# A change to a kernel

A Trainium2 kernel in raw Bass. Each change is traced through the code before it is run; then its result is given, and at the end why.

## The inputs

From the reference program:

~~~python
D_MODEL = 1024
BATCH = 1
SEQ = 512
DEPTH = 1
MEM_LEN = 256
HG_HEADS = 4
HG_KEY_DIM = 128
HG_VAL_DIM = 128
HG_KW = HG_HEADS * HG_KEY_DIM
HG_VW = HG_HEADS * HG_VAL_DIM
HG_CHUNK = 64
ATT_Q_HEADS = 8
ATT_KV_HEADS = 2
ATT_GROUP = ATT_Q_HEADS // ATT_KV_HEADS
ATT_HEAD_DIM = 64
ATT_QW = ATT_Q_HEADS * ATT_HEAD_DIM
ATT_KVW = ATT_KV_HEADS * ATT_HEAD_DIM
WINDOW = 128
ATT_BLOCK = 128
ROPE_THETA = 500000.0
ROT_DIM = ATT_HEAD_DIM // 4
MEM_HEADS = 4
MEM_HEAD_DIM = D_MODEL // MEM_HEADS
D_FF = 2816
CONV_WIDTH = 3
NORM_EPS = 1e-6
IN_SPLITS = (HG_KW, HG_KW, HG_KW, HG_VW, HG_VW, ATT_QW, ATT_KVW, ATT_KVW, D_MODEL, D_MODEL)
IN_COLS = sum(IN_SPLITS)
SPLIT_IDX = [int(c) for c in np.cumsum(IN_SPLITS)[:-1]]
DEPTH_2 = 2
N_EVEN = (DEPTH_2 + 1) // 2
N_ODD = DEPTH_2 // 2
POOL_WINDOWS = (2, 4, 8, 16)
POOL_GROUPS = len(POOL_WINDOWS)
POOL_DIM = D_MODEL // 2
POOL_GROUP_DIM = POOL_DIM // POOL_GROUPS
MLA_HEADS = 8
QK_NOPE_DIM = D_MODEL // 16
Q_BLOCK = 128
def setup_inputs(seed=0):
    out = dict(first_inputs(seed))
    for name, value in second_inputs(seed + 1).items():
        if name != "x":
            out[name + "_2"] = value
    return out
def setup_inputs(seed=0):
    import zlib
    import numpy as np
    out = dict(_drawn_inputs(seed))
    spreads = {}
    factors = {'norm_mix': 3.517,
     'hg_norm': 5.359,
     'attn_sink': 64.0,
     'norm_mem': 8.0,
     'norm_mem_kv': 8.0,
     'norm_ffn': 2.682,
     'conv_b': 7.71,
     'a_q_a_norm_2': 8.0,
     'a_kv_a_norm_2': 5.766,
     'a_q_head_norm_2': 8.0,
     'a_k_head_norm_2': 8.0,
     'ffn2_norm_2': 7.688,
     'a_pool_scale_2': 7.448}
    for name, (base, spread) in spreads.items():
        noise = np.random.default_rng([zlib.crc32(name.encode()), seed]).standard_normal(out[name].shape)
        drawn = base * np.exp(spread * noise) if base else spread * noise
        out[name] = __import__('jax').numpy.asarray(drawn.astype(out[name].dtype))
    for name, factor in factors.items():
        out[name] = (out[name] * factor).astype(out[name].dtype)
    return out
~~~

## The kernel

This version passes the check below. Parts that the changes do not touch are left out, as marked.

~~~python
from contextlib import ExitStack
import numpy as np
import concourse.bass as bass
from concourse import mybir
F32 = mybir.dt.float32
F32R = mybir.dt.float32r
U8 = mybir.dt.uint8
I32 = mybir.dt.int32
ALU = mybir.AluOpType
ACT = mybir.ActivationFunctionType
AX = mybir.AxisListType
P = 128
S = 512
D = 1024
# ... lines 15 to 17 left out
FT = FF // P
# ... lines 19 to 23 left out
MEM_HEADS, MEM_D = 4, 256
MLA_HEADS, MLA_NOPE, MLA_ROPE, MLA_V = 8, 64, 32, 64
MLA_QK = MLA_NOPE + MLA_ROPE
# ... lines 27 to 42 left out
C0, T0 = {}, {}
_c = _t = 0
for _name, _n, _m in PHASES:
    C0[_name], T0[_name] = _c, _t
# ... lines 47 to 53 left out
for _name, _n in [("norm_mix", 8), ("norm_mem", 8), ("norm_mem_kv", 8), ("norm_ffn", 8), ("final_norm", 8),
                  ("ffn1_0", 8), ("ffn1_1", 8), ("mix_0", 8), ("mix_1", 8), ("ffn2_0", 8), ("ffn2_1", 8),
                  ("hg_norm", 4), ("conv_b", 22), ("conv_w0", 22), ("conv_w1", 22), ("conv_w2", 22),
                  ("q_a_norm", 3), ("kv_a_norm", 2), ("q_head", 1), ("k_head", 1), ("k_rope", 1), ("eps_qk", 1), ("pool_scale", 4),
                  ("cc_w0", 8), ("cc_w1", 8), ("cc_w2", 8), ("sink", 8), ("lb0", 8), ("lb1", 8),
                  ("inv_freq", 1), ("rot_sign", 1), ("eps", 1), ("eps_sq", 1), ("both", 8), ("root", 8)]:
    COL[_name] = _at
    _at += _n
NPAR = _at
# ... lines 63 to 69 stand in the diff
def row(tensor, i):
    if isinstance(i, int):
        return tensor[:, i, :]
# ... lines 73 to 77 left out
def free(ap, offset, dims):
    return bass.AP(tensor=ap.tensor, offset=ap.offset + offset, ap=[ap.ap[0]] + dims)
def build(nc, stream, x_in, mem_in, pos_in, par_in, const_in, out):
    ctx = ExitStack()
    with ctx:
        TILE = 4 * S
# ... lines 84 to 88 left out
        def place(name, offset, shape, dt=F32):
            return nc.alloc_sbuf_tensor_at(name, shape, dt, offset=offset)
        H_AT, XH_AT, XL_AT = take(KT * TILE), take(KT * TILE), take(KT * TILE)
        W_AT = [take(4 * CW) for _ in range(6)]
        HID = take(2 * FT * TILE)
        TMP = take(2 * 4 * (S + 8) + 2 * TILE)
# ... lines 95 to 112 left out
        ROPE = take(2 * TILE)
# ... lines 114 to 170 left out
        pm_hi = place("pm_hi", TMP, [P, 2, S], F32R)
        pm_lo = place("pm_lo", TMP + 2 * TILE, [P, 2, S], F32R)
        mo_hi = place("mo_hi", hid(28), [P, KT, S], F32R)
        mo_lo = place("mo_lo", hid(36), [P, KT, S], F32R)
        PAD = 8
        u_p = place("u_p", hid(0), [P, 4, PAD + S])
        lat = place("lat", hid(5), [P, 6, S])
        lat_hi = place("lat_hi", hid(11), [P, 5, S], F32R)
        lat_lo = place("lat_lo", hid(16), [P, 5, S], F32R)
        lat_q2 = place("lat_q2", hid(21), [P, 5, S])
        lat_r = place("lat_r", hid(29), [P, 2, S])
# ... lines 182 to 188 stand in the diff
        causal, twice, sel = pc2[:, 0:P], pc2[:, P:2 * P], pc2[:, 2 * P:2 * P + 224]
        rope = place("rope", ROPE, [P, S])
        ident_r, causal_r = place("ident_r", ROPE + TILE, [P, P], F32R), place("causal_r", ROPE + TILE + 4 * P, [P, P], F32R)
        cat_hi = [place("cat_hi0", hid(36), [P, 4, S], F32R), place("cat_hi1", hid(20), [P, 4, S], F32R)]
        cat_lo = [place("cat_lo0", hid(40), [P, 4, S], F32R), place("cat_lo1", hid(25), [P, 4, S], F32R)]
        q_h = place("q_h", XH_AT, [P, MLA_HEADS, S])
        k_h = place("k_h", XL_AT, [P, MLA_HEADS, S])
        hd_q = [place(f"hd_q{e}", hid(tile), [P, S]) for e, tile in enumerate((34, 35, 8, 9))]
        hd_r, rq = sq, rstd[:, 0:4 * MLA_HEADS]
# ... lines 198 to 207 left out
        ps = nc.alloc_psum_tensor("ps", [P, 8, S], F32)
# ... lines 209 to 211 left out
        hi_ready, lo_ready = sem("hi_ready"), sem("lo_ready")
        chunk_done = sem("chunk_done")
        acc_evac = sem("acc_evac")
# ... lines 215 to 247 left out
        rope2_landed, lat_sq, lat_stat, lat_std, lat_recip, lat_n, lat_hi_ready, lat_ready = (
            sem("rope2_landed"), sem("lat_sq"), sem("lat_stat"), sem("lat_std"), sem("lat_recip"), sem("lat_n"), sem("lat_hi_ready"), sem("lat_ready"))
        u_pad, pool_step, pl_hi_ready, pl_ready, mla_tile, cat0_hi, cat0_ready = (
            sem("u_pad"), sem("pool_step"), sem("pl_hi_ready"), sem("pl_ready"), sem("mla_tile"), sem("cat0_hi"), sem("cat0_ready"))
        mla_const, t5_ready, kr_sum, kr_copied = sem("mla_const"), sem("t5_ready"), sem("kr_sum"), sem("kr_copied")
        hd_sq, hd_stat, hd_std, hd_rstd = sem("hd_sq"), sem("hd_stat"), sem("hd_std"), sem("hd_rstd")
# ... lines 254 to 261 left out
        def pc(name, i, n=1):
            k = COL[name] + i
            return par[:, k:k + n] if isinstance(k, int) else par[:, bass.ds(k, n)]
        def cc(name, n):
            return const_in[:, CCOL[name]:CCOL[name] + n]
        UPS = {f"up{i}": i for i in range(5)}
        FOLLOWED = {
            "mix_out": "norm_mem", "mem_o": "norm_ffn", "down0": "both", "down1": "mix_0",
            "a_out": "ffn2_0", "down2": "ffn1_1", "down3": "mix_1", "c_out": "ffn2_1", "down4": None}
        SCALE = {"mix_out": 1.0, "mem_o": 1.0, "down0": 1.0, "down1": 0.5, "a_out": 1.0, "down2": 0.5, "down3": 0.5,
# ... lines 272 to 279 left out
        def mla_done(engine, i):
            if i in MLA_LAST:
                engine.wait_ge(chunk_done, C0["mla"] + MLA_LAST.index(i) + 1)
            else:
                engine.wait_ge(mla_tile, i + 1 - sum(m < i for m in MLA_LAST))
# ... lines 285 to 290 left out
        WINDOW_BANKS = [[2, 3, 4], [0, 1, 5]]
# ... lines 292 to 315 left out
        def _(sp):
            def load(c, slot):
                src = stream[c] if isinstance(c, int) else stream[bass.ds(c, 1)].rearrange("a p n -> p (a n)")
# ... lines 319 to 337 left out
        def _(act):
            def split_hi(c):
                n, reg = c
                if isinstance(reg, int) and n + reg >= CHUNKS:
                    return
                slot = n % 2
                act.wait_ge(landed[slot], reg * 8 + 16 * (n // 2 + slot))
                if n >= 2:
                    act.wait_ge(chunk_done, reg + (n - 1))
                act.activation(w_hi[slot][:, :], stage[slot][:, :], ACT.Copy).then_inc(hi_ready, 1)
# ... lines 348 to 350 left out
            def residual(name):
                r0, t0, c0 = XR0[name], T0[name], C0[name]
                gain = FOLLOWED[name]
                per = 6 if name.startswith("down") else 2
                def step(it):
                    for pair in range(2):
                        for k in range(per // 2):
                            split_hi((c0 + 2 + pair * (per // 2) + k, it * per))
                        for e in range(2):
                            m = 2 * pair + e
                            if gain:
                                act.wait_ge(acc_evac, it * 4 + t0 + m + 1)
                                act.activation(row(x_hi, it * 4 + m), row(h, it * 4 + m), ACT.Copy,
                                               scale=pc(gain, it * 4 + m)).then_inc(x_hi_ready, 1)
                            if name == "down0":
                                act.wait_ge(both_ss, past(it * 4 + m))
                                act.activation(sq_b[:, e, :], row(h, it * 4 + m), ACT.Square,
                                               scale=pc("root", it * 4 + m)).then_inc(both_sq, 1)
# ... lines 369 to 373 left out
            def up(name):
                c0, t0, f0, conv = C0[name], T0[name], FT * UPS[name], name == "up0"
# ... lines 376 to 483 left out
            def exponentials(v):
                j, p = v // 2, v % 2
                act.wait_ge(wa_max, 2 * v + 2)
                for n in range(BLK):
                    b, c = WINDOW_AT[n]
                    w = len(WINDOW_OF[n]) * P
                    act.activation(w_s[p][:, b, c:c + w], ps[:, WINDOW_BANKS[p][b], c:c + w], ACT.Exp,
                                   bias=small[:, 4 * p + n:4 * p + n + 1], accum_out=small[:, 8 + 4 * p + n:9 + 4 * p + n])
                act.activation(small[:, 16 + 4 * p:20 + 4 * p], small[:, 4 * p:4 * p + 4], ACT.Exp,
                               bias=pc("sink", j + 4 * p)).then_inc(wa_exp, 1)
            def turned(v):
                p = v % 2
                act.wait_ge(wa_turned, v + 1)
                act.activation(w_pT[p][:, 2, :], ps[:, WINDOW_BANKS[p][2], :], ACT.Copy).then_inc(wa_pT_act, 1)
            def out_hi(j):
                act.wait_ge(wa_back, j + 1)
                act.activation(att_hi[:, j, :], ps[:, 7, :], ACT.Copy).then_inc(wa_hi, 1)
# ... lines 501 to 504 left out
            act.activation(va[:, :, :], ps[:, 7, :].rearrange("p (a n) -> p a n", a=BLK), ACT.Copy).then_inc(va_ready, 1)
# ... lines 506 to 514 left out
            def mem_rounded(a, b):
                for k in range(a, b):
                    act.wait_ge(mem_n, k + 1)
                    act.activation(mem_hi[:, k, :], mem_t[:, k % 2, :], ACT.Copy).then_inc(mem_hi_ready, 1)
            c0 = C0["merge"]
            for j in range(4):
                split_hi((c0 + 2 + j, 0))
                for e in range(2):
                    act.wait_ge(mrg_sum, 2 * j + e + 1)
                    act.activation(mrg_hi[:, 2 * j + e, :], gates(j)[1][:, e, :], ACT.Copy).then_inc(mrg_hi_ready, 1)
# ... lines 525 to 528 left out
            act.activation(mem_r, ps[:, 5, 0:MEM], ACT.Sqrt, bias=pc("eps", 0), scale=1.0 / D).then_inc(mem_std, 1)
            mem_rounded(0, KT)
            residual("mix_out")
            def mem_chunks(name, to):
                c0, t0, n0 = C0[name], T0[name], 0 if name == "mem_k" else 4
                def step(it):
                    for j in range(2):
# ... lines 536 to 538 left out
                        act.activation(to(it * 2 + j), ps[:, b:b + 2, 0:MEM], ACT.Copy).then_inc(mem_kv, 1)
# ... lines 540 to 544 left out
            def q_rounded(u):
# ... lines 546 to 548 left out
                act.activation(qm_hi[u % 2][:, :, :], qm[:, :, :], ACT.Copy).then_inc(qm_hi_ready, 1)
            def exponentials(u):
                e = u % 2
                act.wait_ge(ma_max, u * 2 + 2)
                for n in range(BLK):
                    ins = act.activation(m_p[e][:, n, :], ps[:, 4 + n // 2, (n % 2) * MEM:(n % 2 + 1) * MEM], ACT.Exp,
                                         bias=small[:, 4 * e + n:4 * e + n + 1], scale=MEM_D ** -0.5,
# ... lines 556 to 569 left out
            for u in range(MEM_HEADS):
                more = u + 1 < MEM_HEADS
                act.wait_ge(ma_turned, u + 1)
                act.activation(pm_hi[:, :, :], ps[:, 6:8, :], ACT.Copy).then_inc(pm_hi_ready, 1)
# ... lines 574 to 578 left out
                act.activation(mo_hi[:, 2 * u:2 * u + 2, :], ps[:, 6:8, :], ACT.Copy).then_inc(ma_hi, 1)
                if more:
                    divided(u + 1)
                if u + 2 < MEM_HEADS:
                    split_hi((c0 + 4 + u, 0))
# ... lines 584 to 588 left out
            act.activation(both_sum, ps[:, 5, :], ACT.Sqrt, bias=pc("eps_sq", 0), scale=1.0 / D).then_inc(std_ready, 1)
            up("up1")
            stat(NS0["renorm"])
            residual("down1")
# ... lines 593 to 599 stand in the diff
            split_hi((c0 + 3, 0))
            act.wait_ge(rope2_landed, 48)
            act.activation(ident_r[:, :], ident, ACT.Copy).then_inc(mla_const, 1)
            act.activation(causal_r[:, :], causal, ACT.Copy).then_inc(mla_const, 1)
            split_hi((c0 + 4, 0))
            def head_square(i):
                mla_done(act, 8 + i)
                act.wait_ge(hd_stat, 2 + i // 4)
                act.activation(hd_q[i % 4][:, :], ps[:, (t0 + 8 + i) % 4, :], ACT.Square).then_inc(hd_sq, 1)
# ... lines 609 to 612 left out
            act.activation(hd_q[1][:, :], lat[:, 5, :], ACT.Square).then_inc(hd_sq, 1)
            for i in (1, 0):
                act.wait_ge(lat_stat, 2 - i)
# ... lines 616 to 624 stand in the diff
                if i == 3:
                    act.wait_ge(hd_stat, 1)
# ... lines 627 to 644 stand in the diff
            act.wait_ge(hd_stat, 4)
            act.wait_ge(hd_rsplit, 1)
            act.activation(hd_r[:, :], ps[:, 5, :], ACT.Sqrt, bias=pc("eps_qk", 0)).then_inc(hd_std, 1)
            split_hi((c0 + 8, 0))
            def exponentials(v):
                e = v % 2
                act.wait_ge(la_max, 2 * v + 2)
                for n in range(BLK):
                    b, c = CAUSAL_AT[n + 1]
                    w = (n + 1) * P
                    ins = act.activation(l_p[e][:, b, c:c + w], ps[:, 3 * e + b, c:c + w], ACT.Exp, bias=small[:, 4 * e + n:4 * e + n + 1],
                                         scale=rq[:, 8 * n + v:8 * n + v + 1], accum_out=small[:, 8 + 4 * e + n:9 + 4 * e + n])
                ins.then_inc(la_exp, 1)
            def turned(v):
                e = v % 2
                act.wait_ge(la_turned, v + 1)
                act.activation(l_pT[e][:, 1, :], ps[:, 3 * e + 1, :], ACT.Copy).then_inc(la_pT_act, 1)
            def out_hi(pair):
# ... lines 663 to 668 stand in the diff
                    exponentials(v + 1)
                if v >= 3 and v % 2:
                    out_hi(v // 2 - 1)
                if 1 <= v < 5:
                    act.activation(cat_hi[0][:, v - 1, :], u_p[:, v - 1, PAD:PAD + S], ACT.Copy).then_inc(cat0_hi, 1)
                if v == 5:
                    split_hi((c0 + 9, 0))
            out_hi(3)
            residual("a_out")
            stat(NS0["a_out"])
# ... lines 679 to 685 left out
            def conv_mix(it):
                for j in range(2):
                    for k in range(3):
                        split_hi((c0 + 2 + 3 * j + k, it * 6))
                    for e in range(2):
                        act.wait_ge(cz_ready, it * 4 + 2 * j + e + 1)
                        act.activation(row(cc_hi, it * 4 + 2 * j + e), cv[:, e, :], ACT.Copy).then_inc(cc_hi_ready, 1)
# ... lines 693 to 698 left out
        def _(dve):
            for at_start in (rec_ready, mo_ready, mrg_ready, f_ready):
                dve.sem_inc(at_start, 1)
            def split_lo(c):
                n, reg = c
                if isinstance(reg, int) and n + reg >= CHUNKS:
                    return
                slot = n % 2
                dve.wait_ge(hi_ready, reg + (n + 1))
                dve.tensor_tensor(w_lo[slot][:, :], stage[slot][:, :], w_hi[slot][:, :].bitcast(F32),
                                  ALU.subtract).then_inc(lo_ready, 1)
# ... lines 710 to 713 left out
            def residual(name):
                r0, t0, c0, n0 = XR0[name], T0[name], C0[name], N0[name]
                gain, scale = FOLLOWED[name], SCALE[name]
                per = 6 if name.startswith("down") else 2
                def step(it):
                    for pair in range(2):
# ... lines 720 to 724 left out
                        for e in range(2):
# ... lines 726 to 729 left out
                            dve.scalar_tensor_tensor(hm, ps[:, (t0 + m) % 4, :], scale, hm, ALU.mult, ALU.add).then_inc(acc_evac, 1)
                        split_lo((last + 2, it * per))
                        for e in range(2):
                            m = 2 * pair + e
                            if gain:
                                dve.wait_ge(x_hi_ready, it * 4 + (r0 + m + 1))
                                dve.scalar_tensor_tensor(row(x_lo, it * 4 + m), row(h, it * 4 + m), pc(gain, it * 4 + m),
                                                         row(x_hi, it * 4 + m).bitcast(F32), ALU.mult, ALU.subtract).then_inc(x_ready, 1)
# ... lines 738 to 742 left out
            def up(name):
                c0, t0, f0, conv = C0[name], T0[name], FT * UPS[name], name == "up0"
                def step(it):
                    dve.wait_ge(chunk_done, it * 2 + (c0 + 1))
                    for e in range(2):
                        dve.tensor_tensor(gate_b[:, e, 1:1 + S], ps[:, (t0 + e) % 4, :], rstd[:, :], ALU.mult).then_inc(acc_evac, 1)
                    split_lo((c0 + 2, it * 2))
                    dve.wait_ge(f_ready, past(it * 2 + f0))
                    if conv:
                        for e in range(2):
                            f = it * 2 + e
                            g = gate_b[:, e, :]
                            dve.wait_ge(acc_evac, it * 4 + (t0 + e + 1))
                            dve.tensor_scalar(up_b[:, e, :], g[:, 1:1 + S], pc("conv_w1", f), pc("conv_b", f), ALU.mult, ALU.add).then_inc(conv_step, 1)
                            dve.wait_ge(conv_step, it * 6 + 3 * e + 1)
                            dve.scalar_tensor_tensor(up_b[:, e, :], g[:, 0:S], pc("conv_w0", f), up_b[:, e, :], ALU.mult, ALU.add).then_inc(conv_step, 1)
                            dve.wait_ge(conv_step, it * 6 + 3 * e + 2)
                            dve.scalar_tensor_tensor(up_b[:, e, :], g[:, 2:2 + S], pc("conv_w2", f), up_b[:, e, :], ALU.mult, ALU.add).then_inc(conv_step, 1)
                    dve.wait_ge(chunk_done, it * 2 + (c0 + 2))
                    for e in range(2):
                        if conv:
                            dve.wait_ge(silu_ready, it * 2 + (f0 + e + 1))
                        dve.tensor_tensor(up_b[:, e, :], ps[:, (t0 + 2 + e) % 4, :], rstd[:, :], ALU.mult).then_inc(acc_evac, 1)
# ... lines 766 to 802 left out
            c0, t0 = C0["qf"], T0["qf"]
# ... lines 804 to 869 left out
            def ls_heads(it):
# ... lines 871 to 904 left out
                for level in range(9):
                    for e in range(2):
                        a_diag = free(A[e][:, :, :], 0, [[S + P, BLK], [1, P]])
                        bank = 4 + 2 * e + level % 2
# ... lines 909 to 991 left out
            t0 = T0["kv_a"]
# ... lines 993 to 1026 left out
            c0, t0 = C0["merge"], T0["merge"]
# ... lines 1028 to 1054 left out
            def mem_chunks(name, to, hi):
                c0, t0, n0 = C0[name], T0[name], 0 if name == "mem_k" else 4
# ... lines 1057 to 1069 left out
            def q_normed(u):
# ... lines 1071 to 1074 left out
                dve.tensor_tensor(qm[:, :, :], ps[:, b:b + 2, :], free(rstd[:, :], 0, [[0, 2], [1, S]]), ALU.mult).then_inc(acc_evac, 2)
            def q_rest(u):
                dve.wait_ge(acc_evac, t2 + 2 * u + 2)
                dve.wait_ge(qm_hi_ready, u + 1)
                dve.tensor_tensor(qm_lo[u % 2][:, :, :], qm[:, :, :], qm_hi[u % 2][:, :, :].bitcast(F32), ALU.subtract).then_inc(qm_ready, 1)
# ... lines 1080 to 1096 left out
            for u in range(MEM_HEADS):
# ... lines 1098 to 1101 left out
                dve.tensor_tensor(pm_lo[:, :, :], ps[:, 6:8, :], pm_hi[:, :, :].bitcast(F32), ALU.subtract).then_inc(ma_pT, 1)
# ... lines 1103 to 1107 left out
                for d in range(2):
                    dve.tensor_tensor(mo_lo[:, 2 * u + d, :], ps[:, 6 + d, :], mo_hi[:, 2 * u + d, :].bitcast(F32),
                                      ALU.subtract).then_inc(mo_ready, 1)
# ... lines 1111 to 1128 left out
            c0, t0 = C0["a_in"], T0["a_in"]
            def a_in(j, split=True):
                dve.wait_ge(chunk_done, c0 + j + 1)
                for e in range(2):
                    i = 2 * j + e
                    target = lat[:, i, :] if i < 6 else u_p[:, i - 6, PAD:PAD + S]
                    dve.tensor_tensor(target, ps[:, (t0 + i) % 4, :], rstd[:, :], ALU.mult).then_inc(acc_evac, 1)
# ... lines 1136 to 1139 left out
            dve.wait_ge(rope2_landed, 48)
            dve.wait_ge(acc_evac, t0 + 6)
            dve.scalar_tensor_tensor(t5[:, :], lat[:, 5, :], pc("k_rope", 0), rope[:, :], ALU.mult, ALU.mult).then_inc(t5_ready, 1)
# ... lines 1143 to 1146 left out
            def lat_rest(n, i):
                dve.wait_ge(lat_hi_ready, n + 1)
                dve.tensor_tensor(lat_lo[:, i, :], lat[:, i, :], lat_hi[:, i, :].bitcast(F32), ALU.subtract).then_inc(lat_ready, 1)
# ... lines 1150 to 1156 left out
            lat_rest(0, 3)
            lat_rest(1, 4)
            dve.wait_ge(lat_recip, 2)
# ... lines 1160 to 1167 stand in the diff
                    dve.wait_ge(hd_sq, 2 + i)
                elif 8 <= i < 16:
# ... lines 1170 to 1176 stand in the diff
                    ins = dve.tensor_copy(v_mla[:, i - 4, :], src)
                elif i < 16:
                    ins = dve.scalar_tensor_tensor(q_h[:, i - 8, :], src, pc("q_head", 0), rope[:, :], ALU.mult, ALU.mult)
                else:
                    ins = dve.tensor_scalar(u_p[:, i - 16, PAD:PAD + S], src, pc("pool_scale", i - 16), None, ALU.mult)
                ins.then_inc(acc_evac, 1)
# ... lines 1183 to 1213 stand in the diff
                return (small[:, 56 + 4 * e:60 + 4 * e], small[:, 4 * e:4 * e + 4], small[:, 8 + 4 * e:12 + 4 * e],
                        small[:, 24 + 4 * e:28 + 4 * e])
            def maxima(v):
                e = v % 2
                mx, nm, _, _ = cols(e)
                for bank, blocks in enumerate(SCORE_BANKS):
                    dve.wait_ge(la_scores, 3 * v + bank + 1)
# ... lines 1221 to 1224 left out
                if v == 0:
                    dve.wait_ge(hd_rstd, 2)
                dve.wait_ge(la_max, 2 * v + 1)
                dve.scalar_tensor_tensor(nm, mx, -1.0, free(rq, v, [[MLA_HEADS, BLK]]), ALU.mult, ALU.mult).then_inc(la_max, 1)
# ... lines 1229 to 1239 left out
            def out_divided(v):
# ... lines 1241 to 1244 left out
                dve.tensor_tensor(o_t[v // 2 % 2][:, :, half:half + MLA_V], ps[:, 6, :].rearrange("p (a n) -> p a n", a=BLK)[:, :, half:half + MLA_V],
                                  free(rd, 0, [[1, BLK], [0, MLA_V]]), ALU.mult).then_inc(la_ot, 1)
            def out_lo(pair):
                dve.wait_ge(la_hi, pair + 1)
                dve.tensor_tensor(cat_lo[1][:, pair, :], ps[:, 7, :], cat_hi[1][:, pair, :].bitcast(F32), ALU.subtract).then_inc(cat1_ready, 1)
            maxima(0)
            maxima(1)
# ... lines 1252 to 1257 stand in the diff
                if v:
                    out_divided(v - 1)
                if v == 3:
                    split_lo((C0["mla"] + 3, 0))
                if v + 2 < MLA_HEADS:
# ... lines 1263 to 1265 left out
                if v == 6:
                    split_lo((C0["mla"] + 4, 0))
            out_divided(MLA_HEADS - 1)
# ... lines 1269 to 1279 left out
            def conv_taps(it, j):
                for e in range(2):
# ... lines 1282 to 1284 left out
                    dve.tensor_scalar(y, u[:, 2:2 + S], pc("cc_w2", f), None, ALU.mult).then_inc(cv_step, 1)
                    dve.wait_ge(cv_step, it * 12 + (6 * j + 3 * e + 1))
                    dve.scalar_tensor_tensor(y, u[:, 1:1 + S], pc("cc_w1", f), y, ALU.mult, ALU.add).then_inc(cv_step, 1)
                    dve.wait_ge(cv_step, it * 12 + (6 * j + 3 * e + 2))
                    dve.scalar_tensor_tensor(y, u[:, 0:S], pc("cc_w0", f), y, ALU.mult, ALU.add).then_inc(cv_step, 1)
            def conv_mix(it):
                for j in range(2):
# ... lines 1292 to 1299 left out
                    for e in range(2):
                        f = it * 4 + 2 * j + e
                        dve.wait_ge(cc_hi_ready, it * 4 + 2 * j + e + 1)
                        dve.tensor_tensor(row(cc_lo, f), cv[:, e, :], row(cc_hi, f).bitcast(F32), ALU.subtract).then_inc(cc_ready, 1)
# ... lines 1304 to 1309 left out
        def _(pool):
# ... lines 1311 to 1336 left out
            def up(name):
                t0, f0 = T0[name], FT * UPS[name]
                def step(it):
                    for e in range(2):
                        pool.wait_ge(silu_ready, it * 2 + (f0 + e + 1))
                        pool.wait_ge(acc_evac, it * 4 + (t0 + 2 + e + 1))
# ... lines 1343 to 1383 left out
            for m in range(KT):
                pool.tensor_scalar(h[:, m, :], h[:, m, :], pc("final_norm", m), None, ALU.mult).then_inc(renormed, 1)
# ... lines 1386 to 1391 left out
            pool.wait_ge(chunk_done, C0["a_in"])
            pool.memset(u_p[:, :, 0:PAD], 0.0)
# ... lines 1394 to 1399 stand in the diff
                    return u_p[:, g, cut]
                n = slice(g.start, g.stop) if i % 2 else slice(g.start + 3, g.stop + 3)
                return win[:, n, cut]
            for i in range(4):
                if i:
                    pool.wait_ge(pool_step, i)
                g = slice(i, 4)
                pool.tensor_tensor(window(i + 1, g), window(i, g), window(i, g, 1 << i), ALU.add).then_inc(pool_step, 1)
# ... lines 1408 to 1420 stand in the diff
            up("up3")
            sums("down3")
# ... lines 1423 to 1437 left out
        def _(pe):
# ... lines 1439 to 1447 left out
            def begin(c, t, n, reg_c=0, reg_t=0):
                pe.wait_ge(lo_ready, reg_c + (c + 1))
# ... lines 1450 to 1475 left out
            def linear(name, x, ready=None, n=None, before=None, width=S):
                c0, t0 = C0[name], T0[name]
# ... lines 1478 to 1489 left out
            def down(name):
                c0, t0, f0 = C0[name], T0[name], FT * UPS["up" + name[4:]]
                def pair(j, it):
                    t = t0 + 2 * j
                    for i in range(3):
                        c = c0 + 3 * j + i
                        pe.wait_ge(lo_ready, it * 6 + (c + 1))
# ... lines 1497 to 1510 left out
            def first(c):
                for k in range(KT):
                    if c == 0:
                        pe.wait_ge(x_ready, k + 1)
                    if k % 2 == 0:
                        pe.wait_ge(lo_ready if k == 6 else first_lo, c + 1 if k == 6 else 3 * c + k // 2 + 1)
# ... lines 1517 to 1539 left out
            def ls_heads(it):
# ... lines 1541 to 1544 left out
                for level in range(LEVELS):
                    w = 1 << (level - 1) if level else 0
                    for e in range(2):
                        bank = 4 + 2 * e + level % 2
# ... lines 1549 to 1619 left out
            def scores(v):
# ... lines 1621 to 1631 left out
                for b, blocks in enumerate(WINDOW_ORDER):
                    bank = WINDOW_BANKS[p][b]
# ... lines 1634 to 1807 left out
            pe.wait_ge(rope2_landed, 48)
# ... lines 1809 to 1812 left out
            pe.matmul(ps[:, 4, :], sel[:, 0:P], hd_q[1][:, :], start=True, stop=False).then_inc(hd_stat, 1)
            def key_sums():
                pe.wait_ge(hd_sq, 5)
                for g in range(4):
                    mm = pe.matmul(ps[32 * g:32 * g + 32, 4, :], sel[:, P:P + 32], hd_q[KEY_SQUARE[g]][:, :], start=False, stop=True)
                mm.then_inc(hd_stat, 1)
# ... lines 1819 to 1834 stand in the diff
                    for k in range(2):
                        mm = products(ps[:, bank, :], w_at(chunk, k * S + i * P, P), (lat_hi[:, 3 + k, :], lat_lo[:, 3 + k, :]),
                                      k == 0, k == 1)
                elif i < 8:
                    b = i - 4
                    for k in range(2):
                        mm = products(ps[:, bank, :], (lat_hi[:, 3 + k, b * P:(b + 1) * P], lat_lo[:, 3 + k, b * P:(b + 1) * P]),
                                      w_at(chunk, 2 * S + k * S, S), k == 0, k == 1)
                elif i < 16:
                    if i == 8:
                        pe.wait_ge(lat_ready, 5)
                    for k in range(3):
                        mm = products(ps[:, bank, :], w_at(chunk, ((i - 8) % 5) * 3 * P + k * P, P), (lat_hi[:, k, :], lat_lo[:, k, :]),
                                      k == 0, k == 2)
                else:
                    pe.wait_ge(pl_ready, 4)
                    mm = products(ps[:, bank, :], w_at(chunk, 9 * P + (i - 16) * P, P), (pl_hi[:, i - 16, :], pl_lo[:, i - 16, :]), True, True)
                mm.then_inc(chunk_done if i in MLA_LAST else mla_tile, 1)
            def spread(v):
# ... lines 1854 to 1858 left out
                own = free(ident_r[:, :], 32 * (v // 2) + v % 2, [[0, P]])
                out_ap = ps[:, 6 + v % 2, :]
                pe.matmul(out_ap, own, hd_rhi[:, :], start=True, stop=False)
# ... lines 1862 to 1871 stand in the diff
                if i == 5:
# ... lines 1873 to 1882 stand in the diff
                mm = pe.transpose(ps[:, 6, n * P:(n + 1) * P], hd_r[:, n * P:(n + 1) * P], ident)
            mm.then_inc(rq_turned, 1)
            def scores(v):
                e = v % 2
                if v >= 2:
# ... lines 1888 to 1894 stand in the diff
                        w = (n + 1) * P
                        pe.matmul(ps[:, 3 * e + b, at_col:at_col + w], q_h[:, v, n * P:(n + 1) * P], k_h[:, v, 0:w], start=True, stop=False)
                        mm = pe.matmul(ps[:, 3 * e + b, at_col + n * P:at_col + w], ident_r[:, :], causal_r[:, :], start=False, stop=True)
# ... lines 1898 to 1908 left out
            def values(v):
                e = v % 2
                pe.wait_ge(la_pT, v + 1)
# ... lines 1912 to 1917 stand in the diff
                        at = at_col + (n - kb) * P
                        mm = pe.matmul(ps[:, 6, n * P + MLA_V * e:n * P + MLA_V * (e + 1)], l_pT[e][:, b, at:at + P],
# ... lines 1920 to 1928 left out
            def cat(k):
                return cat_hi[k // 4][:, k % 4, :], cat_lo[k // 4][:, k % 4, :]
# ... lines 1931 to 1938 stand in the diff
                    values(v - 1)
                if v == 6:
# ... lines 1941 to 1944 left out
                if v + 2 < MLA_HEADS:
# ... lines 1946 to 1948 left out
            values(MLA_HEADS - 1)
# ... lines 1950 to 1994 left out
def _stream(a):
# ... lines 1996 to 2010 left out
    for layer in range(2):
        out += _up(a["ffn1_w_gate_2"][layer], a["ffn1_w_up_2"][layer]) + _down(a["ffn1_w_down_2"][layer])
        if layer == 0:
            wi = a["a_w_in_2"][0]
            cut = POOL + Q_LORA + KV_LORA
            rope = np.zeros((D, P), np.float32)
# ... lines 2017 to 2033 left out
def _params(a):
    par = np.zeros((P, NPAR), np.float32)
    def put(name, cols):
        par[:cols.shape[0], COL[name]:COL[name] + cols.shape[1]] = cols
# ... lines 2038 to 2066 left out
def _constants():
    c = np.zeros((P, NCONST), np.float32)
    i, j = np.arange(P)[:, None], np.arange(P)[None, :]
    def put(name, a):
        c[:a.shape[0], CCOL[name]:CCOL[name] + a.shape[1]] = a
# ... lines 2072 to 2083 left out
    put("causal", np.where(j <= i, 0.0, NEG))
    put("twice", ((i >= MLA_NOPE) & (j >= MLA_NOPE) & (i % MLA_ROPE == j % MLA_ROPE)).astype(np.float32))
    sel = np.zeros((P, 224))
    for g in range(4):
        sel[MLA_NOPE:MLA_QK, 32 * g:32 * g + 2] = 1.0
    sel[:MLA_NOPE, P] = 1.0
    sel[MLA_NOPE:, P + 1] = 1.0
    sel[:MLA_QK, P + 32] = 1.0
    sel[:MLA_QK, P + 65] = 1.0
    put("sel", sel)
    freq = np.float32(10000.0) ** (-np.arange(0, MLA_ROPE, 2, dtype=np.float32) / np.float32(MLA_ROPE))
# ... lines 2095 to 2103 stand in the diff
    lv = np.arange(7)[None, :, None]
    return (((s >> lv) != (t >> lv)) & ((s >> (lv + 1)) == (t >> (lv + 1)))).astype(np.float32)
def kernel(**inputs):
# ... lines 2107 to 2109 left out
    arrays = {
        "stream": _stream(a),
        "x": np.ascontiguousarray(a["x"][0].T.reshape(KT, P, S).transpose(1, 0, 2)),
        "mem": np.ascontiguousarray(a["mem"][0].T.reshape(KT, P, MEM).transpose(1, 0, 2)),
# ... lines 2114 to 2124 left out
~~~

## The check

Each version is built for the chip and then run in the instruction-level simulator with its race detector on. The run must end, and the outputs must be finite and agree with the reference within bounds. A version can fail by a data race, a semaphore race, a deadlock, NaN or inf, wrong values, a read of memory that it has not written, or a refusal by the build. The simulator fills memory that was never written with NaN and refuses most reads of bytes that still belong to an earlier tile.

## Change 1, to the kernel above

~~~diff
--- before.py
+++ after.py
@@ -63,7 +63,7 @@
 CCOL = {}
 _at = 0
 for _name, _n in [("ident", P), ("ones", P), ("band", 384), ("perm1", P), ("causal", P), ("twice", P), ("sel", 224),
-                  ("rope", S), ("count", 4 * S), ("levels", 7 * P)]:
+                  ("rope", S), ("count", 4 * 16), ("levels", 7 * P)]:
     CCOL[_name] = _at
     _at += _n
 NCONST = _at
@@ -182,7 +182,7 @@
         pl_hi = place("pl_hi", hid(21), [P, 4, S], F32R)
         pl_lo = place("pl_lo", hid(25), [P, 4, S], F32R)
         win = place("win", hid(36), [P, 7, PAD + S])
-        cnt = place("cnt", TMP, [P, 4, S])
+        cnt = place("cnt", TMP, [P, 4, 16])
         v_mla = place("v_mla", hid(29), [P, BLK, MLA_HEADS * MLA_V])
         t5 = place("t5", hid(31), [P, S])
         pc2 = place("pc2", hid(33), [P, 2 * P + 224])
@@ -593,7 +593,7 @@
             act.wait_ge(chunk_done, C0["a_in"])
             act.dma_start(rope[:, :], cc("rope", S)).then_inc(rope2_landed, 16)
             act.dma_start(pc2[:, :], const_in[:, CCOL["causal"]:CCOL["causal"] + 2 * P + 224]).then_inc(rope2_landed, 16)
-            act.dma_start(cnt[:, :, :], cc("count", 4 * S).rearrange("p (a n) -> p a n", a=4)).then_inc(rope2_landed, 16)
+            act.dma_start(cnt[:, :, :], cc("count", 4 * 16).rearrange("p (a n) -> p a n", a=4)).then_inc(rope2_landed, 16)
             stat(NS0["down1"])
             c0, t0 = C0["a_in"], T0["mla"]
             split_hi((c0 + 2, 0))
@@ -616,9 +616,12 @@
                 act.activation(lat_r[:, i, :], ps[:, 5 + i, :], ACT.Sqrt, bias=pc("eps", 0),
                                scale=1.0 / (Q_LORA if i == 0 else KV_LORA)).then_inc(lat_std, 1)
             split_hi((c0 + 5, 0))
-            for n, i in enumerate((3, 4, 0, 1, 2)):
+            def lat_rounded(n, i):
                 act.wait_ge(lat_n, n + 1)
                 act.activation(lat_hi[:, i, :], lat[:, i, :], ACT.Copy).then_inc(lat_hi_ready, 1)
+            lat_rounded(0, 3)
+            lat_rounded(1, 4)
+            split_hi((c0 + 6, 0))
             for i in range(4):
                 mla_done(act, i)
                 src = ps[:, (t0 + i) % 4, :]
@@ -627,18 +630,21 @@
                 act.activation(hd_q[KEY_SQUARE[i]][:, :], src, ACT.Square)
                 act.activation(k_h[0:MLA_NOPE, 2 * i + 1, :], src[MLA_NOPE:2 * MLA_NOPE], ACT.Copy).then_inc(hd_sq, 1)
                 if i == 1:
-                    split_hi((c0 + 6, 0))
+                    for n in range(3):
+                        lat_rounded(2 + n, n)
             act.wait_ge(kr_sum, 1)
-            act.activation(k_h[MLA_NOPE:P, :, :], free(ps[MLA_NOPE:P, 5, :], 0, [[0, MLA_HEADS], [1, S]]), ACT.Copy).then_inc(kr_copied, 1)
-            act.wait_ge(hd_stat, 2)
-            act.activation(hd_r[:, :], ps[:, 4, :], ACT.Sqrt, bias=pc("eps", 0), scale=1.0 / MLA_QK).then_inc(hd_std, 1)
+            for e in range(2):
+                if e:
+                    act.wait_ge(hd_stat, 2)
+                    act.activation(hd_r[:, :], ps[:, 4, :], ACT.Sqrt, bias=pc("eps", 0), scale=1.0 / MLA_QK).then_inc(hd_std, 1)
+                act.activation(k_h[MLA_NOPE:P, 4 * e:4 * e + 4, :], free(ps[MLA_NOPE:P, 5, :], 0, [[0, 4], [1, S]]), ACT.Copy).then_inc(kr_copied, 1)
             split_hi((c0 + 7, 0))
             head_square(0)
             act.wait_ge(hd_rstd, 1)
             act.activation(hd_rhi[:, :], hd_r[:, :], ACT.Copy).then_inc(hd_rhi_ready, 1)
             for i in range(1, 8):
                 head_square(i)
-                if i == 6:
+                if i == 3:
                     for g in range(4):
                         act.wait_ge(pool_step, 8 + g + 1)
                         act.activation(pl_hi[:, g, :], u_p[:, g, PAD:PAD + S], ACT.Copy).then_inc(pl_hi_ready, 1)
@@ -663,6 +669,8 @@
                 act.wait_ge(la_back, pair + 1)
                 act.activation(cat_hi[1][:, pair, :], ps[:, 7, :], ACT.Copy).then_inc(la_hi, 1)
             exponentials(0)
+            mla_done(act, 18)
+            act.activation(u_p[:, 2, PAD:PAD + S], ps[:, 7, :], ACT.Copy, scale=pc("pool_scale", 2)).then_inc(acc_evac, 1)
             for v in range(MLA_HEADS):
                 turned(v)
                 if v + 1 < MLA_HEADS:
@@ -1160,8 +1168,7 @@
             for i in range(3):
                 lat_normed(2 + i, i)
             a_in(4, False)
-            for i in range(3):
-                lat_rest(2 + i, i)
+            split_lo((c0 + 6, 0))
             t0 = T0["mla"]
             def mla_evac(i):
                 if i < 4:
@@ -1170,7 +1177,7 @@
                     dve.wait_ge(hd_sq, i - 2)
                 else:
                     mla_done(dve, i)
-                src = ps[:, (t0 + i) % 4, :]
+                src = ps[:, (t0 + i) % 4 if i < 19 else 6, :]
                 if i < 4:
                     ins = dve.tensor_copy(k_h[0:MLA_NOPE, 2 * i, :], src[0:MLA_NOPE])
                 elif i < 8:
@@ -1183,31 +1190,37 @@
             def key_normed(v):
                 dve.wait_ge(la_spread, v + 1)
                 if v == 0:
-                    dve.wait_ge(kr_copied, 1)
+                    dve.wait_ge(kr_copied, 2)
                 dve.scalar_tensor_tensor(k_h[:, v, :], k_h[:, v, :], pc("k_head", 0), ps[:, 6 + v % 2, :], ALU.mult, ALU.mult).then_inc(la_norm, 1)
             for i in range(7):
                 mla_evac(i)
-                if i == 1:
-                    split_lo((c0 + 6, 0))
+                if i in (1, 2):
+                    for n in range(2 * i - 2, min(2 * i, 3)):
+                        lat_rest(2 + n, n)
             dve.wait_ge(hd_std, 1)
             dve.reciprocal(hd_r[:, :], hd_r[:, :]).then_inc(hd_rstd, 1)
             mla_evac(7)
-            split_lo((C0["mla"] + 2, 0))
-            mla_evac(8)
             dve.wait_ge(hd_rstd, 1)
             dve.wait_ge(hd_rhi_ready, 1)
             dve.tensor_tensor(hd_rlo[:, :], hd_r[:, :], hd_rhi[:, :].bitcast(F32), ALU.subtract).then_inc(hd_rsplit, 1)
+            mla_evac(8)
             mla_evac(9)
+            split_lo((C0["mla"] + 2, 0))
             for i in range(2, 8):
                 mla_evac(8 + i)
                 for v in SPREAD_AT[i]:
                     key_normed(v)
-                if i == 6:
+                if i == 2:
+                    dve.wait_ge(pool_step, 8)
+                    for g in range(4):
+                        u = u_p[:, g, PAD:PAD + S]
+                        dve.scalar_tensor_tensor(u, win[:, g if g % 2 == 0 else g + 3, PAD:PAD + S], 0.5 ** (g + 1), u, ALU.mult, ALU.subtract).then_inc(pool_step, 1)
+                if i == 4:
                     for g in range(4):
                         dve.wait_ge(pl_hi_ready, g + 1)
                         dve.tensor_tensor(pl_lo[:, g, :], u_p[:, g, PAD:PAD + S], pl_hi[:, g, :].bitcast(F32), ALU.subtract).then_inc(pl_ready, 1)
-            for i in range(16, 20):
-                mla_evac(i)
+            mla_evac(16)
+            mla_evac(17)
             dve.wait_ge(rq_turned, 1)
             dve.reciprocal(rq.rearrange("p (n m g) -> p n m g", n=BLK, m=2), free(ps[:, 6, :], 0, [[P, BLK], [1, 2], [32, 4]])).then_inc(hd_rstd, 1)
             def cols(e):
@@ -1252,6 +1265,8 @@
             for v in range(MLA_HEADS):
                 denominators(v)
                 turned(v)
+                if v == 0:
+                    mla_evac(19)
                 if 2 <= v < 6:
                     dve.wait_ge(cat0_hi, v - 1)
                     dve.tensor_tensor(cat_lo[0][:, v - 2, :], u_p[:, v - 2, PAD:PAD + S], cat_hi[0][:, v - 2, :].bitcast(F32), ALU.subtract).then_inc(cat0_ready, 1)
@@ -1394,6 +1409,7 @@
             pool.memset(win[:, :, 0:PAD], 0.0).then_inc(u_pad, 1)
             pool.wait_ge(u_pad, 1)
             pool.wait_ge(acc_evac, T0["a_in"] + 10)
+            pool.wait_ge(lo_ready, C0["mla"] + 2)
             def window(i, g, shift=0):
                 cut = slice(PAD - shift, PAD + S - shift)
                 if i == 0:
@@ -1408,13 +1424,8 @@
             pool.wait_ge(rope2_landed, 48)
             pool.wait_ge(pool_step, 4)
             for g in range(4):
-                b = window(g + 1, slice(g, g + 1))
+                b = window(g + 1, slice(g, g + 1))[:, :, 0:16]
                 pool.tensor_tensor(b, b, cnt[:, g:g + 1, :], ALU.mult).then_inc(pool_step, 1)
-            for g in range(4):
-                b = window(g + 1, slice(g, g + 1))
-                pool.wait_ge(pool_step, 4 + g + 1)
-                u = u_p[:, g:g + 1, PAD:PAD + S]
-                pool.tensor_tensor(u, b, u, ALU.subtract).then_inc(pool_step, 1)
             sums("a_out")
             up("up2")
             sums("down2")
@@ -1819,16 +1830,16 @@
             def query_sums(m):
                 pe.wait_ge(hd_sq, 9 + 4 * m)
                 if m == 0:
-                    pe.wait_ge(kr_copied, 1)
+                    pe.wait_ge(kr_copied, 2)
                 for g in range(4):
                     mm = pe.matmul(ps[32 * g:32 * g + 32, 5, :], sel[:, P + 32 + 32 * m:P + 64 + 32 * m], hd_q[g][:, :], start=(m == 0), stop=(m == 1))
                 mm.then_inc(hd_stat, 1)
             x_tiles(4, 4, KT)
-            c, t = C0["mla"], T0["mla"]
             def mla_out(i):
+                c, t = C0["mla"], T0["mla"]
                 chunk = c + sum(i > m for m in MLA_LAST)
                 begin(chunk, t + i, 1)
-                bank = (t + i) % 4
+                bank = (t + i) % 4 if i < 18 else 25 - i
                 if i < 4:
                     if i == 0:
                         pe.wait_ge(lat_ready, 2)
@@ -1862,10 +1873,10 @@
                 pe.matmul(out_ap, own, hd_rlo[:, :], start=False, stop=True).then_inc(la_spread, 1)
             for i in range(2):
                 mla_out(i)
-            for i in range(2, 6):
+            for i in range(2, 7):
                 mla_out(i)
             key_sums()
-            for i in range(6, 9):
+            for i in range(7, 9):
                 mla_out(i)
             for i in range(1, 8):
                 mla_out(8 + i)
@@ -1873,10 +1884,9 @@
                     query_sums(0)
                 for v in SPREAD_AT.get(i, []):
                     spread(v)
-            for i in range(16, 20):
-                mla_out(i)
-                if i == 17:
-                    query_sums(1)
+            mla_out(16)
+            query_sums(1)
+            mla_out(17)
             pe.wait_ge(la_norm, MLA_HEADS)
             pe.wait_ge(hd_std, 2)
             for n in range(BLK):
@@ -1888,7 +1898,7 @@
                     pe.wait_ge(la_pT, v - 1)
                     pe.wait_ge(la_pT_act, v - 1)
                 else:
-                    pe.wait_ge(acc_evac, T0["a_out"] - 1 + e)
+                    pe.wait_ge(acc_evac, T0["a_out"] - 2)
                 for blocks in SCORE_BANKS:
                     for n in blocks:
                         b, at_col = CAUSAL_AT[n + 1]
@@ -1912,6 +1922,8 @@
                 pe.wait_ge(la_pT_act, v + 1)
                 if v:
                     pe.wait_ge(la_ot, v)
+                else:
+                    pe.wait_ge(acc_evac, T0["a_out"])
                 for n in range(BLK):
                     for kb in range(n + 1):
                         b, at_col = CAUSAL_AT[BLK - kb]
@@ -1931,8 +1943,12 @@
             c, t = C0["a_out"], T0["a_out"]
             scores(0)
             scores(1)
+            mla_out(18)
             for v in range(MLA_HEADS):
                 turn(v)
+                if v == 0:
+                    pe.wait_ge(hd_rstd, 2)
+                    mla_out(19)
                 if v >= 3 and v % 2:
                     back(v // 2 - 1)
                 if v:
@@ -2095,9 +2111,9 @@
     ang = np.arange(S, dtype=np.float32)[:, None] * freq[None, :]
     cos, sin = np.cos(ang).T, np.sin(ang).T
     put("rope", np.concatenate([np.ones((MLA_NOPE, S)), cos, cos, -sin, sin]))
-    count = np.stack([1.0 / np.minimum(np.arange(1, S + 1), 2 << g) for g in range(4)])
+    count = np.stack([(2 << g) / np.minimum(np.arange(1, 17), 2 << g) for g in range(4)])
     put("levels", _level_masks().reshape(P, -1))
-    put("count", np.broadcast_to(count.reshape(1, -1), (P, 4 * S)))
+    put("count", np.broadcast_to(count.reshape(1, -1), (P, 4 * 16)))
     return c
 def _level_masks():
     s, t = np.arange(P)[:, None, None], np.arange(P)[None, None, :]
~~~

### Trace

1. Hunks in order.
- `count` shrinks from 4*512 to 4*16 columns, with `cnt` as [P,4,16] and its DMA to match.
- ACT splits the lat rounding (3,4, then 0,1,2) around `split_hi((c0 + 6, 0))`. The `kr_copied` copy becomes two halves with the key Sqrt between them. The `pl_hi` casts move from i==6 to i==3.
- ACT evacuates tile 18 from bank 7 into `u_p[:, 2]` and increments `acc_evac`.
- DVE reorders `lat_rest`, `split_lo` and `hd_rsplit`. It takes over the pool subtraction, moves `pl_lo` to i==4, and evacuates 19 from bank 6 inside the v loop.
- Pool waits on `lo_ready`, scales 16 columns only, and loses the subtraction.
- PE moves `key_sums` and `query_sums(1)`, places tiles 18 and 19 inside attention in banks 7 and 6, and changes its `acc_evac` waits.
- The constants become (2<<g)/min.

2. Count arithmetic. Is the average still right? The table holds (2<<g)/min(t+1, 2<<g) for t=0..15, and DVE multiplies by `0.5 ** (g + 1)` = 1/(2<<g). At g=0, t=0 that is 2·½ = 1; at g=3, t=0, 16/16 = 1; at g=3, t=15, 1/16. Past t=15 the factor is 1 for every g. The operation (win·s) − u matches the removed `b - u`. Shapes: `[:, :, 0:16]` is [P,1,16], as is `cnt[:, g:g+1, :]`. CCOL, the DMA slice and `put` all use 64 columns. Arithmetic and shapes agree.

3. Which `win` slot holds each final sum? `window(i)` uses slots g for odd i and g+3 for even i. Final i is g+1, so g=0→0, 1→4, 2→2, 3→6. The DVE index `g if g % 2 == 0 else g + 3` gives 0,4,2,6. Step 2 writes slots 2:4 and step 3 writes slot 6, so no finished slot is overwritten.

4. `pool_step`. Pool contributes 4 adds and 4 scalings. DVE `wait_ge(pool_step, 8)` therefore needs all eight, because DVE's own four come after it. ACT waits for 9..12, which only DVE's in-order increments can reach. Pool had waited on `acc_evac` for a_in, so DVE's own earlier `u_p` writes are ordered before the in-place update.

5. Does Pool's `lo_ready >= C0["mla"] + 2` deadlock? `MLA_LAST` is not printed, but the weight offsets suggest 7, 12, 19. Chunk a_in+6 (mla chunk 1) is split by DVE right after `a_in(4, False)`, well before the i==2 wait. Its `hi_ready` comes from ACT after `lat_rounded(1, 4)`, which needs `lat_n` 2, issued earlier, and the last a_in chunk from PE. Nothing points back, so the wait is met.

6. lat order. PE tile 0 needs `lat_ready` 2, supplied by `lat_rest(0,3)` and `(1,4)`. ACT rounds 0,1,2 after i==1. DVE after `mla_evac(1)` runs n=0,1 (waiting `lat_hi_ready` 3,4), and after `mla_evac(2)` n=2 (waiting 5). `mla_evac(2)` needs `hd_sq` 4 from ACT i=2, which follows the rounding. Tile 8 needs `lat_ready` 5, met before `mla_evac(3)`. `hd_q` at hid 8, 9 overlays lat rows 3, 4; those were read before `lat_ready` 2, which PE awaited before tile 0.

7. Key part. `key_sums` now follows tile 6, whose bank needs evacuation 2, which does not depend on `key_sums`. ACT copies half 0, waits `hd_stat` 2, takes the Sqrt, and copies half 1. `key_normed` and `query_sums` both moved to `kr_copied` 2, so bank 5 and `k_h` rows 64..127 are covered for both halves.

8. The middle loop. ACT `head_square(0)` waits for tile 8; then `hd_rstd` 1 arrives from DVE after evacuations 0..6. DVE `hd_rsplit` needs `hd_rhi_ready`, and only afterwards `mla_evac(8)`; tiles 9, 10, 11 on PE need evacuations 5, 6, 7 only. ACT at i==3 waits `pool_step` 12, set by DVE at i==2 after `mla_evac(10)` (`hd_sq` 8, from `head_square(2)`). PE spread for i=2 needs `hd_rsplit`, now earlier. `head_square(4)` waits for `query_sums(0)` after tile 13, which needs evacuation 9 and the `split_lo` after it. DVE `pl_lo` at i==4 finds `pl_hi_ready` already given. No cycle closes.

9. Tile banks at the attention start. The old waits T0-1 and T0 for scores 0 and 1 fit T0["mla"] being a multiple of 4: tiles 16, 17 use banks 0, 1, and banks 2, 3 end with 14, 15. `T0["a_out"] - 2` means 18 evacuations, all on DVE and in order. ACT's increment for 18 follows `mla_out(18)`, which follows both scores on PE, so it cannot stand in for one of the eighteen.

10. Bank 7. Spreads with odd v wrote it, and DVE's reads ended before `la_norm` 8, which PE awaits before its transposes. Bank 6 held the transposes, read by the `rq` reciprocal; PE waits `hd_rstd` 2 before `mla_out(19)`. `values(0)` writes bank 6 after `acc_evac >= T0["a_out"]`, which needs both 18 and 19. `back(0)`, in bank 7, follows that on PE.

11. Two engines now increment `acc_evac`, 18 on ACT and 19 on DVE, unordered with each other. Could a wait be met by the wrong one? The only printed wait in that range is T0["a_out"] in full; the T0-1 wait is gone. Later a_out increments cannot occur before `values(0)`. The rest of `begin` is left out; by bank reuse it would need t+15 and t+16, already met by the 18. No ambiguous wait appears.

12. Lateness of 18 and 19. They read `pl_hi` at hid 21..24 and `pl_lo` at 25..28 during attention. `cat_hi[1]` (20..23) and `cat_lo[1]` (25..28) are first written after `la_back` 1, behind tile 19 on PE. The places of `l_p`, `l_pT` and `o_t` are left out; whatever lives beside `cat` cannot share those rows, and only hid 24 stays unproved. Weights: `split_hi((c0 + 9, 0))` reuses the slot only after tile 19's `chunk_done`.

13. `u_p[:, 2]` written by ACT and read by ACT at v==3: is there a wait between? `turned(2)` waits `la_turned` 3, PE `turn(2)` follows `values(0)`, and that waited for the full `acc_evac`. The Trainium skill's vector-engine page warns that engine order alone does not make such a reread safe; here a semaphore chain does. `u_p[:, 3]` at v==4 rides on the same chain, and DVE's `cat_lo` waits on `cat0_hi`. The overwrite of `u_p` by 18 follows `pl_ready` 4, awaited by PE at tile 16, so `pl_lo`'s read is over.

14. Attention deadlock check. ACT after `exponentials(0)` needs tile 18, behind `scores(1)` only. DVE at v==0 needs tile 19, behind `turn(0)` and `hd_rstd` 2, both earlier. `values(0)` needs `la_pT`, given by DVE `turned(0)` before `mla_evac(19)`. The names `c, t` are local to `mla_out` now, so rebinding them to a_out does not disturb 18 and 19; DVE's tile 19 uses constant bank 6.

15. Weighing. No fault was found. The riskiest access is `values(0)` writing bank 6 and `back` writing bank 7 after the late tiles; `pe.wait_ge(acc_evac, T0["a_out"])` closes both. Residual doubt lies in the unseen placements and in the detector's view of two engines incrementing `acc_evac`. The forecast is that the version passes.

Verdict before the run: it passes the check (chance of passing: 85 in 100).

### Result

The version passed the check. It also gave the right result on a Trainium2 chip.

## Why change 1 passed

A near version failed with a semaphore race:

~~~text
SemaphoreRace: DVE (I-4116) waits for semaphore $215 pool_step >= 6, which can be met by Pool (I-5706) (incremented it to 6) and also by DVE (I-4114) (incremented it to 9): on hardware the wait may pass after either.
~~~

From that version to this one:

~~~diff
--- before.py
+++ after.py
@@ -1212,6 +1212,6 @@
                     key_normed(v)
                 if i == 2:
+                    dve.wait_ge(pool_step, 8)
                     for g in range(4):
-                        dve.wait_ge(pool_step, 4 + g + 1)
                         u = u_p[:, g, PAD:PAD + S]
                         dve.scalar_tensor_tensor(u, win[:, g if g % 2 == 0 else g + 3, PAD:PAD + S], 0.5 ** (g + 1), u, ALU.mult, ALU.subtract).then_inc(pool_step, 1)
@@ -1836,6 +1836,6 @@
                 mm.then_inc(hd_stat, 1)
             x_tiles(4, 4, KT)
-            c, t = C0["mla"], T0["mla"]
             def mla_out(i):
+                c, t = C0["mla"], T0["mla"]
                 chunk = c + sum(i > m for m in MLA_LAST)
                 begin(chunk, t + i, 1)
~~~

The risky point is a semaphore with two producers. Pool raises `pool_step` eight times, four window adds and four scalings. After this change DVE also raises it four times, in the subtraction loop it took over, so a count no longer says by itself whose work is finished.

`dve.wait_ge(pool_step, 8)` stands before the loop, ahead of any DVE increment. At that point eight can only mean all eight Pool increments, so every scaled `win` block is ready. ACT's later waits for 9 to 12 need DVE's four increments on top.

The near version waited inside the loop with `dve.wait_ge(pool_step, 4 + g + 1)`. The message names the wait for 6, which is g=1: Pool's increment to 6 can meet it, and so can DVE's own earlier one, seen as the step to 9. With Pool at 5, DVE's g=0 increment would make 6, and the g=1 subtraction could read a block whose first 16 columns are not yet scaled (that order was not run). The wait for 6 does not count DVE's g=0 increment, which is ordered neither after that wait nor after Pool's sixth increment, and so it races. The second hunk of that diff is a separate repair that the message does not concern: without it, `mla_out(18)` and `mla_out(19)` would take `c, t` as rebound to `a_out`.

In the kernel before the change the same threshold stood in Pool's loop, `pool.wait_ge(pool_step, 4 + g + 1)`. There Pool made every printed increment in its own order, so the sixth was always the scaling of g=1.

The trace in hindsight. Step 4 decided the case: it counts Pool's eight increments, notes that `wait_ge(pool_step, 8)` "needs all eight, because DVE's own four come after it", and sees that 9 to 12 need DVE. It does not say why a wait per block would fail; the near run shows that.

Step 5 inferred `MLA_LAST` as 7, 12, 19 from weight offsets. Step 11 guessed the wait inside `begin`, and step 12 left the places of `l_p`, `l_pT` and `o_t` and the row hid 24 open. The pass settles, for the simulator, the doubt about ACT and DVE both raising `acc_evac` and about those unseen placements; the correct chip result is a separate run and does not prove the absence of every race.

To carry over. When work moves to a second engine that keeps incrementing the same semaphore, recheck each wait: where all the increments are by 1, as here, each increment that it does not count must be ordered after the wait or after the increments that it counts, as one wait for the first producer's full count, placed before the second producer's first increment, ensures here.
